# A change to a kernel

A Trainium2 kernel in raw Bass. Each change is traced through the code before it is run; then its result is given, and at the end why.

## The inputs

From the reference program:

~~~python
D_MODEL = 2048
BATCH = 1
SEQ = 256
DEPTH = 1
GRID_W = 64
D_MIX = D_MODEL
NH_A = 4
DH_A = D_MIX // 2 // NH_A
W_A = NH_A * DH_A
NH_B = 8
DH_B = (D_MIX - W_A) // NH_B
W_B = NH_B * DH_B
CHUNK = 64
WIN_ROWS_MAX = 8
WIN_COLS = 16
D_FF = ((8 * D_MODEL // 3 + 255) // 256) * 256
CONV_W = 3
N_MOD = 6
N_GATES = 4 * NH_A
IN_SIZES = (W_A, W_A, W_A, W_A, N_GATES, W_B, W_B, W_B)
IN_COLS = sum(IN_SIZES)
IN_SPLITS = tuple(int(s) for s in np.cumsum(IN_SIZES)[:-1])
EPS = 1e-6
DEPTH_2 = 2
N_MIXERS = 2
N_A = (DEPTH_2 + N_MIXERS - 1) // N_MIXERS
N_B = DEPTH_2 // N_MIXERS
NORM_EPS = 1e-6
SGU_BLOCK = 128
SGU_WIDTH = 2 * D_MODEL
SGU_GROUPS = 16
SGU_GROUP_DIM = SGU_WIDTH // SGU_GROUPS
MLA_HEADS = 16
Q_LORA_RANK = 448
KV_LORA_RANK = 512
QK_NOPE_DIM = 128
QK_ROPE_DIM = 64
V_HEAD_DIM = 128
MLA_WIDTH = MLA_HEADS * V_HEAD_DIM
ROPE_THETA = 10000.0
Q_BLOCK = 128
_drawn_inputs = setup_inputs
def setup_inputs(seed=0):
    out = dict(first_inputs(seed))
    for name, value in second_inputs(seed + 1).items():
        if name != "x":
            out[name + "_2"] = value
    return out
def setup_inputs(seed=0):
    import zlib
    import numpy as np
    out = dict(_drawn_inputs(seed))
    spreads = {}
    factors = {'g_norm1': 8.0,
     'g_head_a': 8.0,
     'rpb': 8.0,
     'g_norm2': 8.0,
     'conv_b': 8.0,
     'ada_b_2': 3.246,
     'post_g_2': 2.752,
     'sgu_norm_g_2': 6.012,
     'sgu_b_s_2': 5.077,
     'mla_q_norm_g_2': 8.0,
     'mla_kv_norm_g_2': 3.817}
    for name, (base, spread) in spreads.items():
        noise = np.random.default_rng([zlib.crc32(name.encode()), seed]).standard_normal(out[name].shape)
        drawn = base * np.exp(spread * noise) if base else spread * noise
        out[name] = __import__('jax').numpy.asarray(drawn.astype(out[name].dtype))
    for name, factor in factors.items():
        out[name] = (out[name] * factor).astype(out[name].dtype)
    return out
~~~

## The kernel

This version passes the check below. Parts that the changes do not touch are left out, as marked.

~~~python
from contextlib import ExitStack
import concourse.bass as bass
import numpy as np
from concourse import mybir
F32 = mybir.dt.float32
F32R = mybir.dt.float32r
ALU = mybir.AluOpType
ACT = mybir.ActivationFunctionType
AX = mybir.AxisListType
P = 128
D = 2048
KC = D // P
T = 256
TT = T // P
WCOLS = 512
PIECE = 2048
SLOTS = 4
HSLOTS = 3
AHEAD = 2
ASLOTS = 4
HBANKS = 4
EPS = 1e-6
NEG = -1e30
NH_A, DH_A = 4, 256
NH_B, DH_B = 8, 128
GRID_W, WIN_COLS = 64, 16
D_FF = 5632
FC = D_FF // P
FH = FC // 2
SGU_W = 4096
SC = SGU_W // P
GROUPS = 16
MH, NOPE, ROPE, VD = 16, 128, 64, 128
QR, KVR = 448, 512
HEADW = NOPE + 2 * ROPE + NOPE
SCALE_A = DH_A ** -0.5
SCALE_B = DH_B ** -0.5
SCALE_M = (NOPE + ROPE) ** -0.5
GROW = 36
GWIDE = 64 + GROW
GPAD = KC * GWIDE + P - GWIDE
COLUMNS = {"ka": (8, 1), "qa": (8, 1), "oa": (8, 1), "qb": (8, 1), "kb": (8, 1), "w_out": (16, 1),
           "w_up0": (2 * FH, 1), "w_down0": (16, 2), "w_up1": (2 * FH, 1), "w_down1": (16, 2), "sgu_e": (6, 1), "sgu_u": (SC - 6, 1),
           "sgu_z": (SC, 1), "lat": (8, 1), "mla_z": (16, 1)}
TOKENS = {"va": 2, "vb": 2, "sgu_v": 8, "sgu_out": 4, "mla_v": 4, "mla_out": 4}
PARTS = {"mla_v": 1, "sgu_out": 8}
HALVED = ["ka", "qa", "qb", "kb", "oa", "w_up0", "w_up1", "sgu_u", "sgu_z", "lat", "mla_z"]
W_IN = ["ka", "qa", "va", "qb", "kb", "vb", "oa"]
STAGES = W_IN + ["w_out", "w_up0", "w_down0", "w_up1", "w_down1", "sgu_e", "sgu_v", "sgu_u", "sgu_z", "sgu_out", "lat", "mla_z",
                 "mla_v", "heads", "mla_out"]
NPIECES, NUSES, PBASE, UBASE, HBASE, TBASE, _q, _u, _h, _t = {}, {}, {}, {}, {}, {}, 0, 0, 0, 0
for _name in STAGES:
    PBASE[_name], UBASE[_name], HBASE[_name], TBASE[_name] = _q, _u, _h, _t
    if _name in COLUMNS:
        NPIECES[_name], NUSES[_name] = COLUMNS[_name][0] * COLUMNS[_name][1], COLUMNS[_name][0]
    elif _name in TOKENS:
        NPIECES[_name], NUSES[_name] = PARTS.get(_name, 4) * TOKENS[_name], TT * TOKENS[_name]
        _t += TOKENS[_name]
    else:
        NPIECES[_name], NUSES[_name] = MH, 0
    _q += NPIECES[_name]
    _u += NUSES[_name]
    _h += NUSES[_name] if _name in HALVED else 0
TOTAL = _q
STAGE_OF = [(n, j) for n in STAGES for j in range(NPIECES[n])]
SH1, SC1, GA1, SH2, SC2, GA2, S0, C0, G0, S1, C1, G1 = range(12)
UNITS = 2
UCOLS = D // UNITS
APIECES = 16
APIECE = D // P // APIECES * UCOLS
QUARTERS = 4
QCOLS = D // QUARTERS
FIRST_PIECES = QUARTERS * KC
K_PE = [[3, 6, 9, 12], [3, 6, 9, 12], [3, 6, 9, 12], [3, 6, 9]]
FIRST_LOADS = [KC + 3, 2 * KC - 1, 2 * KC + 3]
# ... lines 76 to 82 stand in the diff
             ("sgu_u", 0, 26, 20), ("sgu_z", 0, 32, 28), ("sgu_out", 0, 28, 24), ("mla_z", 0, 16, 16)]
ADA_AT, _p = {}, FIRST_PIECES
for _s, _j, _slots, _n in ADA_SPANS:
    for _i in range(_n):
        _at = PBASE[_s] + _j + _i * _slots // _n
        ADA_AT.setdefault(_at, []).append(_p)
        _p += 1
assert _p == 12 * UNITS * APIECES
FOLDS = [(GA1, 1), (SH2, 2), (GA2, 1), (S0, 2), (G0, 1), (S1, 2), (G1, 1)]
FOLD_UNITS = 6
BLOCK = 32
LINE = 16
HSTEP = PIECE + 4 * LINE
CENTRED = {("w_down0", 1), ("w_down1", 1)}
PCOL, _n = {}, 0
for _name, _cols in [("c", KC), ("c2", KC), ("bias", 12 * KC), ("g1", KC), ("ghead", 8), ("g2", KC),
                     ("conv", FC * 4), ("gfinal", KC), ("pre", 2 * KC), ("post", 2 * KC), ("gsgu", SC),
                     ("gq", 4), ("gkv", 4), ("bi", 1)]:
    PCOL[_name] = _n
    _n += _cols
NPAR = _n
PAIRS = KC // 2
NORMS = ["norm2", "final"]
ADDED = {n: (PAIRS - 1) * (i + 1) for i, n in enumerate(NORMS)}
SQUARED = {n: (PAIRS + 1) * (i + 1) for i, n in enumerate(NORMS)}
SUMS = {n: i + 1 for i, n in enumerate(["norm1", "norm2", "final", "finalg", "pre1", "kv", "q"])}
ROUGH = ["norm2", "pre0", "pre1"]
EARLY = {"w_up0": 6, "sgu_e": 6, "lat": 8}
EARLY_OF = {"w_up0": "norm2", "sgu_e": "pre0", "lat": "pre1"}
RW = 2 * T + 4 * LINE
ROUGH_AT = {11: range(0, 3), 12: range(3, 6), 13: range(6, 9), 14: range(9, 12), 15: range(12, 15)}
PARTS_OF = {"norm2": [range(0, 3), range(3, 6), range(6, 9), range(9, 12), range(12, 16), range(0)],
            "pre0": [range(0, 3), range(3, 6), range(6, 9), range(9, 12), range(12, 16), range(0)],
            "pre1": [range(0), range(0, 3), range(3, 5), range(5, 8), range(8, 10), range(10, 13), range(13, 16), range(0)]}
GAP_SPLITS = {"pre1": ("lat", 2)}
H_NORMS = ["norm1", "norm2", "pre0", "pre1"]
A_STEPS = {("va", 7): ("scores", 0), ("qb", 1): ("mix", 0), ("qb", 3): ("norm", 0),
           ("qb", 4): ("scores", 1), ("qb", 6): ("mix", 1), ("kb", 0): ("norm", 1),
           ("kb", 1): ("scores", 2), ("kb", 3): ("mix", 2), ("kb", 5): ("norm", 2),
           ("kb", 6): ("scores", 3), ("vb", 0): ("mix", 3), ("vb", 2): ("norm", 3)}
A_SQUARES = {("qb", 2): 0, ("qb", 7): 1, ("kb", 4): 2, ("vb", 1): 3}
B_WAVES = {("vb", 3): 0, ("vb", 4): 1, ("vb", 5): 2, ("vb", 7): 3, ("oa", 0): 4, ("oa", 1): 5, ("oa", 2): 6, ("oa", 3): 7,
           ("oa", 4): 8, ("oa", 5): 9}
W_IN_PIECES = [(n, j) for n in W_IN for j in range(8)]
class Chain:
    def __init__(self, eng, sem):
        self.eng, self.sem, self.count = eng, sem, 0
    def link(self, ins):
        ins.then_inc(self.sem, 1)
        self.count += 1
        self.eng.wait_ge(self.sem, self.count)
def build(nc, a):
    with ExitStack() as ctx:
        base = (nc.sbuf_base + 63) // 64 * 64
        cursor = [0]
        def at_(name, shape, offset, dt=F32):
            assert base + 4 * (offset + int(np.prod(shape[1:]))) <= nc.sbuf_usable_end, name
            return nc.alloc_sbuf_tensor_at(name, shape, dt, offset=base + 4 * offset)
        def sb(name, shape, dt=F32):
            o = cursor[0]
            cursor[0] += (int(np.prod(shape[1:])) + LINE - 1) // LINE * LINE
            return at_(name, shape, o, dt)
        def high_slot(q):
            return q % HSLOTS * HSTEP + (0 if (STAGE_OF[q][0] in COLUMNS or STAGE_OF[q][0] == "heads") and STAGE_OF[q] not in CENTRED else LINE)
        def raw_(q, n):
            return raw[:, q % SLOTS, 0:n]
        def lo_(q, n):
            return w_lo[:, q % SLOTS, 0:n]
        def hi_(q, n):
            return w_hi[:, high_slot(q):high_slot(q) + n]
        def sem(name):
            return ctx.enter_context(nc.semaphore(name))
        x = sb("x", [P, KC, T])
        o_h = cursor[0]
        h = sb("h", [P, KC, 2 * T], F32R)
        o_raw = cursor[0]
        raw = sb("raw", [P, SLOTS, PIECE])
# ... lines 160 to 184 left out
        nt = sb("nt", [P, 4, T])
# ... lines 186 to 223 left out
        h_sgu = work("h_sgu", [P, KC, 2 * T], 0, F32R)
        v_sgu = at_("v_sgu", [P, TT, SGU_W], o_h)
        gu = work("gu", [P, SC, T], 2 * SGU_W)
        y_of = [at_("y0", [P, KC, 2 * T], o_h, F32R), work("y1", [P, KC, 2 * T], 2 * SGU_W, F32R)]
        stmp = at_("stmp", [P, 2, 2 * T], o_ssq)
        mixw = [at_(f"mixw{s}", [P, 2, 2 * P], o_nt + 512 * s) for s in range(2)] + \
               [work(f"mixw{s}", [P, 2, 2 * P], 16384 + 512 * (s - 2)) for s in (2, 3)]
        ztmp = at_("ztmp", [P, 4, T], o_nt)
        rs1 = at_("rs1", [P, T], o_ssq)
        pre_bufs = [nt[:, 0:2, :], nt[:, 2:4, :], ssq[:, :, :], sqt[:, :, :]]
        y0_tok = work("y0_tok", [P, TT, D], 0)
        sq_out0 = work("sq_out0", [P, WCOLS], 4096)
        diag0 = work("diag0", [P, TT, P], 4608)
        lat = work("lat", [P, 8, T], 0)
        lat_hl = work("lat_hl", [P, 8, 2 * T], 2048, F32R)
        lsq = work("lsq", [P, 8, T], 6144)
        zo = work("zo", [P, MH, T], 8192)
        y_tok = work("y_tok", [P, TT, D], 8192)
        sq_out = work("sq_out", [P, WCOLS], 2048)
        diag = work("diag", [P, TT, P], 2560)
        cst = work("cst", [P, 1024], 16384)
        turn, mask_m, cos, sin = cst[:, 0:256], cst[:, 256:640], cst[0:ROPE, 0:256], cst[0:ROPE, 640:896]
        rot, twice = cst[0:ROPE, 896:1024], cst[ROPE:P, 896:1024]
        kr_both = work("kr_both", [P, T], 13312)
        kr1, kr_sum = kr_both[0:ROPE, :], kr_both[ROPE:P, :]
        kro = work("kro", [P, T], 12288)
        krt = work("krt", [P, T], 12544)[0:ROPE, :]
        hd = [work(f"hd{j}", [P, 1408], o) for j, o in enumerate((0, 6144, 13568, 14976))]
        qn = [b[:, 0:256] for b in hd]
        qr = [b[:, 256:512] for b in hd]
        kn = [b[:, 512:768] for b in hd]
        pr = [b[:, 1024:1408] for b in hd]
        v_lat = [at_(f"v_lat{g}", [P, TT, WCOLS], o) for g, o in enumerate((o_h + 4096, o_h + 5120, o_h + 6144, o_ssq))]
        pt = [work(f"pt{j}", [P, 384], o) for j, o in enumerate((1408, 7552))] + \
             [at_(f"pt{j}", [P, 384], o_nt + 384 * (j - 2)) for j in (2, 3)]
        rough = {"norm2": [work("rough_up", [P, KC, 2 * T + 2 * LINE], 7184, F32R)],
                 "pre0": [at_("rough_sgu0", [P, KC - 2, RW], o_h + 3 * LINE, F32R), work("rough_sgu1", [P, 2, RW], 13360, F32R)],
                 "pre1": [work("rough_lat", [P, KC, RW], 7216, F32R)]}
        early_bias = {"norm2": work("early_bias_up", [P, 8], 7184 + 2 * T + 8),
                      "pre0": at_("early_bias_sgu", [P, 8], o_h + 3 * LINE + 2 * T + 8),
                      "pre1": work("early_bias_lat", [P, 8], 7216 + 2 * T + 8)}
        pm = [ctx.enter_context(nc.psum_tensor(f"pm{b}", [P, 512], F32)) for b in range(2)]
        px = [ctx.enter_context(nc.psum_tensor(f"px{b}", [P, 512], F32)) for b in range(4)]
        pv = ctx.enter_context(nc.psum_tensor("pv", [P, 512], F32))
        ps = ctx.enter_context(nc.psum_tensor("ps", [P, 512], F32))
        ring = [pm[0], pm[1], ps]
        bank_a = [ring[(UBASE["heads"] + j) % 3] for j in range(3)] + [pv]
        pn = px[0]
        const_in = sem("const_in")
        ident_in = sem("ident_in")
        mask_in = sem("mask_in")
        x_in = sem("x_in")
        mix_const_in = sem("mix_const_in")
        wmask_in = sem("wmask_in")
        bias_in = sem("bias_in")
        mla_const_in = sem("mla_const_in")
        hi_ready = sem("hi_ready")
        lo_ready = sem("lo_ready")
        piece_done = sem("piece_done")
        ada_used = sem("ada_used")
        ada_rowed = sem("ada_rowed")
        row_copied = sem("row_copied")
        unit_summed = sem("unit_summed")
        unit_taken = sem("unit_taken")
        sel_in = sem("sel_in")
        fold_summed = sem("fold_summed")
        fold_taken = sem("fold_taken")
        silu_c = sem("silu_c")
        ones_set = sem("ones_set")
        x_sq = sem("x_sq")
        x_sq_taken = sem("x_sq_taken")
        sq_ready = sem("sq_ready")
        sq_added = sem("sq_added")
        pre_sq = sem("pre_sq")
        pre_added = sem("pre_added")
        pre_summed = sem("pre_summed")
        ss_ready = sem("ss_ready")
        ms_ready = sem("ms_ready")
        std_ready = sem("std_ready")
        rstd_ready = sem("rstd_ready")
        xn_ready = sem("xn_ready")
        hh_ready = sem("hh_ready")
        h_ready = sem("h_ready")
        x_ready = sem("x_ready")
        gain_set = sem("gain_set")
        rough_hi = sem("rough_hi")
        rough_ready = sem("rough_ready")
        dve_step = sem("dve_step")
        act_step = sem("act_step")
        gw_hi_ready = sem("gw_hi_ready")
        gw_lo_ready = sem("gw_lo_ready")
        gate_ps = sem("gate_ps")
        gate_rows = sem("gate_rows")
        gate_exp = sem("gate_exp")
        rows_ready = sem("rows_ready")
        bcol_ps = sem("bcol_ps")
        bcol_ready = sem("bcol_ready")
        a_scores = sem("a_scores")
        a_arg = sem("a_arg")
        a_exp = sem("a_exp")
        a_probs = sem("a_probs")
        a_num = sem("a_num")
        a_sq = sem("a_sq")
        ecol_ready = sem("ecol_ready")
        a_hf = sem("a_hf")
        a_diag = sem("a_diag")
        a_turned = sem("a_turned")
        a_ms = sem("a_ms")
        a_std = sem("a_std")
        a_out = sem("a_out")
        a_gated = sem("a_gated")
        mix_ready = sem("mix_ready")
        b_scores = sem("b_scores")
        b_negmax = sem("b_negmax")
        b_exp = sem("b_exp")
        b_probs = sem("b_probs")
        b_pt = sem("b_pt")
        b_ptsb = sem("b_ptsb")
        b_num = sem("b_num")
        b_out = sem("b_out")
        mix_hi = sem("mix_hi")
        half_out = sem("half_out")
        tokens_0 = sem("tokens_0")
        tap_ready = sem("tap_ready")
        conv_ready = sem("conv_ready")
        gelu_ready = sem("gelu_ready")
        glu_ready = sem("glu_ready")
        glu_hi_ready = sem("glu_hi_ready")
        oa_gated = sem("oa_gated")
        gu_ready = sem("gu_ready")
        glu_lo_ready = sem("glu_lo_ready")
        sqg_ready = sem("sqg_ready")
        sqg_added = sem("sqg_added")
        v_mean = sem("v_mean")
        v_sq = sem("v_sq")
        v_var = sem("v_var")
        v_std = sem("v_std")
        v_normed = sem("v_normed")
        vm_ready = sem("vm_ready")
        vm_taken = sem("vm_taken")
        z_silu = sem("z_silu")
        y_ready = sem("y_ready")
        y_hi_ready = sem("y_hi_ready")
        y_lo_ready = sem("y_lo_ready")
        lat_sq = sem("lat_sq")
        lat_added = sem("lat_added")
        lat_normed = sem("lat_normed")
        lat_hi_ready = sem("lat_hi_ready")
        lat_lo_ready = sem("lat_lo_ready")
        kr_rot = sem("kr_rot")
        kr_ready = sem("kr_ready")
        kr_twice = sem("kr_twice")
        kro_ready = sem("kro_ready")
        m_proj = sem("m_proj")
        m_qn = sem("m_qn")
        m_rope = sem("m_rope")
        m_scores = sem("m_scores")
        m_negmax = sem("m_negmax")
        m_exp = sem("m_exp")
        m_probs = sem("m_probs")
        m_pt = sem("m_pt")
        m_ptsb = sem("m_ptsb")
# ... lines 386 to 409 left out
        def mod(v, c):
            c = c + v * KC
            return mods[:, c:c + 1] if isinstance(c, int) else mods[:, bass.ds(c, 1)]
# ... lines 413 to 416 left out
        def whole(ap):
            return ap.bitcast(F32)
# ... lines 419 to 432 left out
        def elems(q):
            stage, j = STAGE_OF[q]
            return {"w_down0": 11 * P, "w_down1": 11 * P, "heads": 4 * HEADW}.get(stage, PIECE)
# ... lines 436 to 462 left out
        def _(sp):
            sp.dma_start(par[:, :], a["par"]).then_inc(const_in, 16)
            sp.dma_start(flat(x[:, :, :]), a["x"]).then_inc(x_in, 16)
            def load_piece(q):
# ... lines 467 to 473 left out
                sp.dma_start(raw_(q, elems(q)), src).then_inc(slot_full[q % SLOTS], 16)
            for p in range(FIRST_PIECES):
# ... lines 476 to 481 left out
                if p in FIRST_LOADS:
                    load_piece(FIRST_LOADS.index(p))
            for q in range(len(FIRST_LOADS), TOTAL):
                load_piece(q)
                if q == len(FIRST_LOADS):
# ... lines 487 to 493 left out
        def _(pe):
# ... lines 495 to 505 left out
            def columns(stage, c, src, need=None, late=None, order=None):
# ... lines 507 to 510 left out
                for part in range(parts):
                    q = piece(stage, c * parts + part)
                    count = elems(q) // P
                    if late is not None:
                        late()
                    pe.wait_ge(lo_ready, q + 1)
                    wh, wl = (halves(w(q, count * P), count) for w in (hi_, lo_))
# ... lines 518 to 526 left out
            def early_tile(stage, c, kc):
                n, q, r = UBASE[stage] + c, piece(stage, c), rough_part(EARLY_OF[stage], kc)
                dst = ring[n % 3]
                if kc == 0:
                    if n >= 3:
                        pe.wait_ge(bank_free[n % 3], n // 3)
                    pe.wait_ge(lo_ready, q + 1)
                wh, wl = (halves(w(q, PIECE), KC) for w in (hi_, lo_))
# ... lines 535 to 541 left out
            def column_pair(stage, src, need):
# ... lines 543 to 545 left out
                pe.wait_ge(lo_ready, q + 2)
                for kc in range(KC):
                    need(kc)
                    hl, hi = src(kc)
                    for c in range(2):
                        dst = ring[(n + c) % 3]
                        wh, wl = (halves(w(q + c, PIECE), KC) for w in (hi_, lo_))
# ... lines 553 to 556 left out
            def tokens(stage, blk, need=None, after=None, src=lambda kc: h[:, kc, :]):
                n, parts = UBASE[stage] + TT * blk, PARTS.get(stage, 4)
                for part in range(parts):
                    q = piece(stage, parts * blk + part)
                    pe.wait_ge(lo_ready, q + 1)
                    wh, wl = (halves(w(q, PIECE), 4) for w in (hi_, lo_))
# ... lines 563 to 624 left out
            def h_needed(norm):
                return lambda kc: pe.wait_ge(h_ready, H_NORMS.index(norm) * KC + kc + 1)
# ... lines 627 to 638 left out
            def gate_part(q):
                pe.wait_ge(gw_lo_ready, 1)
                for kc in range(4 * q, 4 * q + 4):
                    pe.wait_ge(h_ready, kc + 1)
# ... lines 643 to 648 left out
            def column_part(c, q):
                pe.wait_ge(lo_ready, c + 1)
                wh, wl = halves(hi_(c, PIECE), KC), halves(lo_(c, PIECE), KC)
                for kc in range(4 * q, 4 * q + 4):
                    pe.wait_ge(h_ready, kc + 1)
# ... lines 654 to 778 left out
            for part in W_IN:
# ... lines 780 to 782 left out
                else:
                    for c in range(8):
                        if part != "ka" or c >= len(FIRST_LOADS):
# ... lines 786 to 909 left out
            for g in range(TOKENS["mla_v"]):
                n, q = UBASE["mla_v"] + TT * g, piece("mla_v", g)
                pe.wait_ge(lo_ready, q + 1)
                wh, wl = (halves(w(q, PIECE), 4) for w in (hi_, lo_))
# ... lines 914 to 927 left out
            def project(hn, kcs):
                A, B, q = bank_a[hn % HBANKS], px[hn % HBANKS], piece("heads", hn)
                wh, wl = (halves(w(q, 4 * HEADW), 4) for w in (hi_, lo_))
                for kc in kcs:
                    if kc == 0:
# ... lines 933 to 937 left out
                        pe.wait_ge(lo_ready, q + 1)
# ... lines 939 to 1015 left out
        def _(act):
            chain = Chain(act, act_step)
            def split(q):
                if q >= HSLOTS:
                    act.wait_ge(piece_done, q - HSLOTS + 1)
                n = elems(q)
                act.wait_ge(slot_full[q % SLOTS], (q // SLOTS + 1) * 16)
                act.activation(hi_(q, n), raw_(q, n), ACT.Copy).then_inc(hi_ready, 1)
# ... lines 1024 to 1062 left out
            def modulate(norm, shift, chunks=range(KC)):
                k = H_NORMS.index(norm)
                for kc in chunks:
                    act.wait_ge(xn_ready, k * KC + kc + 1)
                    act.activation(h_of(norm)[:, kc, 0:T], nt[:, kc % 4, :], ACT.Identity, bias=mod(shift, kc)).then_inc(hh_ready, 1)
# ... lines 1068 to 1083 left out
            def first_chunks(q):
                act.wait_ge(unit_taken, 2 * q + 2)
                modulate("norm1", SH1, range(4 * q, 4 * q + 4))
# ... lines 1087 to 1317 left out
            act.wait_ge(h_ready, 3 * KC)
# ... lines 1319 to 1401 left out
                act.activation(pre_bufs[p % 4], x[:, 2 * p:2 * p + 2, :], ACT.Square).then_inc(pre_sq, 1)
            root("pre1")
            for c in range(8):
                begin(*("lat", c + 1) if c < 7 else ("mla_z", 0))
                early_shift("lat", c, lat[:, c, :])
                modulate("pre1", S1, PARTS_OF["pre1"][c])
                if c == 0:
                    act.dma_start(cst[:, :], a["mla_cst"]).then_inc(mla_const_in, 16)
            def gate_z(c):
                summed("mla_z", c)
                act.activation(zo[:, c, :], zo[:, c, :], ACT.Silu).then_inc(z_silu, 1)
            for c in range(MH):
                if c:
                    begin("mla_z", c)
                if c == 0:
                    for free, n in last_freed("lat"):
                        act.wait_ge(free, n)
                    for part in range(2):
                        act.activation(lsq[:, 4 * part:4 * part + 4, :], lat[:, 4 * part:4 * part + 4, :], ACT.Square).then_inc(lat_sq, 1)
                if c:
                    gate_z(c - 1)
                first_half("mla_z", c, zo[:, c, :])
                if c in (3, 5):
                    root({3: "kv", 5: "q"}[c])
                if c == 14:
                    act.wait_ge(kr_twice, 1)
                    act.activation(kro[:, :], px[1][:, T:2 * T], ACT.Copy).then_inc(kro_ready, 1)
                if c == 7:
                    for part in range(2):
                        act.wait_ge(lat_normed, part + 1)
                        act.activation(lat_hl[:, 4 * part:4 * part + 4, 0:T], lat[:, 4 * part:4 * part + 4, :], ACT.Copy).then_inc(lat_hi_ready, 1)
            gate_z(MH - 1)
            for g in range(TOKENS["mla_v"]):
                begin("mla_v", g)
                for tt in range(TT):
                    if tt == 0:
                        act.wait_ge(tokens_0, TBASE["mla_v"] + g + 1)
                    else:
                        act.wait_ge(piece_done, piece("mla_v", g + 1))
                    act.activation(v_lat[g][:, tt, :], bank("mla_v", TT * g + tt)[:, :], ACT.Copy).then_inc(freed("mla_v", TT * g + tt)[0], 1)
            def projected(hn):
                j = hn % HBANKS
                act.wait_ge(piece_done, piece("heads", hn + 1))
                act.activation(qn[j], bank_a[j][:, 0:T], ACT.Copy).then_inc(m_qn, 1)
                act.activation(kn[j], px[j][:, 0:T], ACT.Copy).then_inc(m_proj, 1)
            def head_high(hn):
                act.wait_ge(head_free[hn % HBANKS], hn // HBANKS + 1)
                act.activation(h[:, hn, 0:T], zo[:, hn, :], ACT.Copy).then_inc(m_hi, 1)
            def exponents(hn):
                j = hn % HBANKS
                act.wait_ge(m_negmax, hn + 1)
                for lo, tt in ((0, 0), (P, 1)):
                    keys = P * (tt + 1)
                    ex = act.activation(pr[j][:, lo:lo + keys], pr[j][:, lo:lo + keys], ACT.Exp, bias=small_m[j // 2][:, j % 2, 1, tt:tt + 1],
                                        accum_out=small_m[j // 2][:, j % 2, 2, tt:tt + 1])
                ex.then_inc(m_exp, 1)
            def turned(hn):
                j = hn % HBANKS
                act.wait_ge(m_pt, hn + 1)
                act.activation(pt[j][:, :], px[j][:, 0:3 * P], ACT.Copy).then_inc(m_ptsb, 1)
            for s in range(MH + 3):
                if 1 <= s <= MH:
                    projected(s - 1)
                if s < MH:
                    begin("heads", s)
                if s >= 3:
                    head_high(s - 3)
                if 1 <= s <= MH:
                    exponents(s - 1)
                if 2 <= s < MH + 2:
                    turned(s - 2)
                if s >= MH:
                    begin("mla_out", s - MH)
            act.activation(stat[0][:, 11:12], ones[:, 0:1], ACT.Sqrt)
            for blk in range(TOKENS["mla_out"]):
                for j in range(3 if blk == 0 else 0, 4):
                    begin("mla_out", 4 * blk + j)
# ... lines 1479 to 1484 stand in the diff
                pool.tensor_tensor(buf[:, 0, :], buf[:, 0, :], buf[:, 1, :], ALU.add).then_inc(pre_added, 1)
        @block.vector
        def _(dve):
            chain = Chain(dve, dve_step)
            tt_ = dve.tensor_tensor
            ts_ = dve.tensor_scalar
            stt = dve.scalar_tensor_tensor
            def split(q):
                dve.wait_ge(hi_ready, q + 1)
                n = elems(q)
                tt_(lo_(q, n), raw_(q, n), whole(hi_(q, n)),
                    ALU.subtract).then_inc(lo_ready, 1)
            def add_ada(p):
                u, k = divmod(p, APIECES)
                cond, dst = 0 if u < 6 * UNITS else 1, acc[:, :]
                dve.wait_ge(ada_full[p % ASLOTS], p // ASLOTS * 16 + 16 - FIRST_PIECES // 8 * 16)
                w, c = ada[:, p % ASLOTS, :], csil[:, cond, k:k + 1]
                if k == 0:
                    ins = ts_(dst, w, c, None, ALU.mult)
                else:
                    ins = stt(dst, w, c, dst, ALU.mult, ALU.add)
                if k == APIECES - 1:
                    chain.link(ins)
                    turned = ada[:, p % ASLOTS, :]
                    chain.link(dve.transpose(turned, acc[:, :]))
                    ins = dve.tensor_reduce(fold[:, u % FOLD_UNITS, :], turned.rearrange("p (j b) -> p j b", b=BLOCK), AX.X, ALU.add)
                ins.then_inc(ada_used, 1)
                dve.wait_ge(*ada_used_by(p))
            def take_group(n):
                v, count = FOLDS[n]
                cols = slice(v * KC, (v + count) * KC)
                bias = slice(PCOL["bias"] + cols.start, PCOL["bias"] + cols.stop)
                dve.wait_ge(fold_summed, n + 1)
                sums = pv[:, 0:count * D // BLOCK].rearrange("p (c j) -> p c j", j=P // BLOCK)
                for j in range(P // BLOCK):
                    rows = slice(BLOCK * j, BLOCK * (j + 1))
                    ins = tt_(mods[rows, cols], sums[rows, :, j], par[rows, bias], ALU.add)
                ins.then_inc(fold_taken, 1)
                dve.wait_ge(fold_taken, n + 1)
            def take(q, v):
                dve.wait_ge(unit_summed, 2 * q + 2 - v)
                cols = slice(v * KC + 4 * q, v * KC + 4 * q + 4)
                tt_(mods[:, cols], unit_bank[v][:, 0:4], par[:, PCOL["bias"] + cols.start:PCOL["bias"] + cols.stop],
                    ALU.add).then_inc(unit_taken, 1)
                dve.wait_ge(unit_taken, 2 * q + 2 - v)
            def begin(stage, j=0, urgent=None, ahead=True):
                q = piece(stage, j)
                if ahead and q + AHEAD < TOTAL:
                    split(q + AHEAD)
                if urgent is not None:
                    urgent()
                for p in ADA_AT.get(q, ()):
                    add_ada(p)
            def second_half(stage, c, dst):
                dve.wait_ge(half_out, halved(stage, c))
                tt_(dst, dst, bank(stage, c)[:, T:2 * T], ALU.add).then_inc(freed(stage, c)[0], 1)
            def first_piece(q, k):
                p = q * KC + k
                dve.wait_ge(ada_full[p % 8], (p // 8 + 1) * 16)
                dst, c = acc_first[:, q % 2, :], csil[:, 0, k:k + 1]
                if k == 0:
                    ins = ts_(dst, first_buf(p), c, None, ALU.mult)
                else:
                    dve.wait_ge(ada_used, N_DVE[q] + K_DVE[q].index(k))
                    ins = stt(dst, first_buf(p), c, dst, ALU.mult, ALU.add)
                ins.then_inc(ada_used, 1)
            def first_xn(q):
                take(q, 1)
                cols = slice(4 * q, 4 * q + 4)
                chain.link(stt(gain[:, 0, cols], mods[:, SC1 * KC + cols.start:SC1 * KC + cols.stop], 1.0, pcols("g1", 4, 4 * q),
                               ALU.add, ALU.mult))
                if q:
                    dve.wait_ge(h_ready, 4 * q)
                for kc in range(4 * q, 4 * q + 4):
                    stt(nt[:, kc % 4, :], x[:, kc, :], gain[:, 0, kc:kc + 1], rstd[:, :], ALU.mult, ALU.mult).then_inc(xn_ready, 1)
            def first_low(q):
                for kc in range(4 * q, 4 * q + 4):
                    dve.wait_ge(hh_ready, kc + 1)
                    stt(h[:, kc, T:2 * T], nt[:, kc % 4, :], mod(SH1, kc), whole(h[:, kc, 0:T]), ALU.add, ALU.subtract).then_inc(h_ready, 1)
            def clear_squares(*more):
                for buf in more:
                    dve.memset(flat(buf[:, :, :]), 0.0)
                chain.link(dve.memset(flat(ssq[:, :, :]), 0.0))
            def add_squares(name, p):
                dve.wait_ge(sq_ready, p + 1 + SQUARED[name] - (PAIRS + 1))
                tt_(ssq[:, :, :], ssq[:, :, :], sqt[:, :, :], ALU.add).then_inc(sq_added, 1)
            def rsqrt_mean(name, width, half=0, dst=rstd, src=pn):
                dve.wait_ge(ss_ready, SUMS[{"final": "finalg", "kv": "q"}.get(name, name)])
                ts_(rstd[:, :], src[:, half * T:(half + 1) * T], 1.0 / width, EPS, ALU.mult, ALU.add).then_inc(ms_ready, 1)
                dve.wait_ge(std_ready, SUMS[name])
                chain.link(dve.reciprocal(dst[:, :], rstd[:, :]))
            def modulation(norm, g, gc, scale):
                ins = stt(gain[:, H_NORMS.index(norm), :], mods[:, scale * KC:(scale + 1) * KC], 1.0, pcols(g, KC, gc), ALU.add, ALU.mult)
                if norm == "pre0":
                    chain.link(ins)
                    k = H_NORMS.index(norm)
                    ins = tt_(gain[:, k, :], gain[:, k, :], pcols("gfinal", KC), ALU.mult)
                if norm in ROUGH:
                    ins.then_inc(gain_set, 1)
                    dve.wait_ge(gain_set, ROUGH.index(norm) + 1)
                else:
                    chain.link(ins)
            def rough_shift(norm, shift):
                dve.wait_ge(rough_hi, rough_count(norm, -1))
                for r, at, n in rough_shifts(norm):
                    ins = tt_(r[:, :, 2 * T + 1], mods[:, shift * KC + at:shift * KC + at + n], whole(r[:, :, 2 * T]), ALU.subtract)
                ins.then_inc(rough_ready, 1)
            def rough_low(norm, kc):
                k, r = H_NORMS.index(norm), rough_part(norm, kc)
                dve.wait_ge(rough_hi, rough_count(norm, kc))
                stt(r[:, 0:T], x[:, kc, :], gain[:, k, kc:kc + 1], whole(r[:, T:2 * T]), ALU.mult, ALU.subtract).then_inc(rough_ready, 1)
            def early_scale(stage, c, dst):
                dve.wait_ge(piece_done, done(stage, c))
                tt_(dst, bank(stage, c)[:, 0:T], rstd[:, :], ALU.mult)
                dve.tensor_reduce(early_bias[EARLY_OF[stage]][:, c:c + 1], bank(stage, c)[:, T:T + 2], AX.X, ALU.add).then_inc(freed(stage, c)[0], 1)
            def part_scaled(norm, c):
                k, chunks = H_NORMS.index(norm), PARTS_OF[norm][c]
                if chunks and chunks[0]:
                    dve.wait_ge(h_ready, k * KC + chunks[0])
                for kc in chunks:
                    stt(nt[:, kc % 4, :], x[:, kc, :], gain[:, k, kc:kc + 1], rstd[:, :], ALU.mult, ALU.mult).then_inc(xn_ready, 1)
            def part_shifted(norm, c, shift):
                k = H_NORMS.index(norm)
                for kc in PARTS_OF[norm][c]:
                    dve.wait_ge(hh_ready, k * KC + kc + 1)
                    stt(h_of(norm)[:, kc, T:2 * T], nt[:, kc % 4, :], mod(shift, kc), whole(h_of(norm)[:, kc, 0:T]), ALU.add, ALU.subtract).then_inc(h_ready, 1)
            def normed(norm, shift):
                k = H_NORMS.index(norm)
                def xn(kc):
                    stt(nt[:, kc % 4, :], x[:, kc, :], gain[:, k, kc:kc + 1], rstd[:, :], ALU.mult, ALU.mult).then_inc(xn_ready, 1)
                for kc in range(3):
                    xn(kc)
                for kc in range(KC):
                    dve.wait_ge(hh_ready, k * KC + kc + 1)
                    stt(h[:, kc, T:2 * T], nt[:, kc % 4, :], mod(shift, kc), whole(h[:, kc, 0:T]), ALU.add, ALU.subtract).then_inc(h_ready, 1)
                    if kc + 3 < KC:
                        if kc:
                            dve.wait_ge(h_ready, k * KC + kc)
                        xn(kc + 3)
            def residual(stage, c, gate):
                dve.wait_ge(piece_done, done(stage, c))
                xc, src = x[:, c, :], bank(stage, c)
                chain.link(stt(xc, src[:, 0:T], mod(gate, c), xc, ALU.mult, ALU.add))
                stt(xc, src[:, T:2 * T], mod(gate, c), xc, ALU.mult, ALU.add).then_inc(freed(stage, c)[0], 1)
            dve.memset(ones[:, :], 1.0).then_inc(ones_set, 1)
            dve.memset(gates[0:GROW, :, :], 0.0)
            dve.wait_ge(silu_c, 1)
            for q in range(QUARTERS):
                for k in K_DVE[q]:
                    first_piece(q, k)
                    if (q, k) == (0, 10):
                        rsqrt_mean("norm1", D)
                    if (q, k) == (0, 14):
                        dve.wait_ge(gw_hi_ready, 1)
                        tt_(gw_lo[:, :], gw[:, :], whole(gw_hi[:, :]), ALU.subtract).then_inc(gw_lo_ready, 1)
# ... lines 1640 to 1652 stand in the diff
                    dve.wait_ge(gate_ps, 1)
                    chain.link(ts_(gates[G, 0, :], px[0][G, 0:T], pcol("bi", 0, G), None, ALU.add))
                    chain.link(ts_(gates[G, 1, :], px[0][64:GWIDE, 0:T], pcol("bi", 0, slice(64, GWIDE)), None, ALU.add))
                    stt(gates[G, 2, :], gates[G, 1, :], -1.0, gates[G, 1, :], ALU.mult, ALU.min).then_inc(gate_rows, 1)
                elif n == 1:
                    dve.wait_ge(gate_exp, 1)
                    chain.link(stt(gates[G, 1, :], gates[G, 1, :], 0.0, gates[G, 3, :], ALU.min, ALU.subtract))
                    for rows, step in ((slice(0, NH_A), 1), (slice(32, GROW), -1)):
                        chain.link(dve.tensor_tensor_scan(gates[rows, 4, ::step], ones[rows, 0:1].to_broadcast([NH_A, T]),
                                                          gates[rows, 1, ::step], 0.0, ALU.mult, ALU.add))
                    chain.link(tt_(gates[G, 5, :], gates[G, 0, :], gates[G, 4, :], ALU.subtract))
                elif n == 2:
                    for rows, step in ((slice(0, NH_A), 1), (slice(32, GROW), -1)):
                        chain.link(dve.tensor_tensor_scan(gates[rows, 6, ::step], gates[rows, 5, ::step], gates[rows, 5, ::step],
                                                          -3.0e38, ALU.max, ALU.max))
                    chain.link(ts_(neg_rows[G, 0:T], gates[G, 6, :], -1.0, None, ALU.mult))
                    stt(gates[G, 7, :], gates[G, 4, :], -1.0, gates[G, 6, :], ALU.mult, ALU.subtract).then_inc(rows_ready, 1)
                else:
                    dve.wait_ge(bcol_ps, 1)
                    dve.tensor_copy(bcol[:, :, :, :].rearrange("p a b c -> p (a b c)"), px[1][:, 0:4 * GROW]).then_inc(bcol_ready, 1)
            def a_head_scores(hd_):
                dve.wait_ge(a_scores, hd_ + 1)
                if hd_ == 0:
                    dve.wait_ge(mask_in, 16)
                if hd_:
                    dve.wait_ge(a_num, hd_)
                for d in range(2):
                    tt_(halves(decay[:, d, :]), over(px[1 + d][:, 0:T], 2), halves(mask_a[:, d, :]), ALU.add).then_inc(a_arg, 1)
                for d in range(2):
                    dve.wait_ge(a_exp, 2 * hd_ + d + 1)
                    stt(decay[:, d, :], px[0][:, :], SCALE_A, decay[:, d, :], ALU.mult, ALU.mult).then_inc(a_probs, 1)
            def a_head_mix(hd_):
                dve.wait_ge(a_num, hd_ + 1)
                if hd_ == 0:
                    dve.wait_ge(ecol_ready, 1)
                den, bound = halves(px[3][:, 0:4]), bcol[:, 1, :, hd_:hd_ + 33:32]
                norm = halves(small_a[:, 0, :])
                chain.link(stt(norm, den, -1.0, bound, ALU.mult, ALU.max))
                chain.link(tt_(norm, den, norm, ALU.max))
                chain.link(dve.reciprocal(small_a[:, 0, :], small_a[:, 0, :]))
                for tc in range(TT):
                    ins = ts_(hf[:, tc, :], px[1][:, tc * DH_A:(tc + 1) * DH_A], small_a[:, 0, 2 * tc:2 * tc + 1], None, ALU.mult)
                chain.link(ins)
                for tc in range(TT):
                    ins = stt(hf[:, tc, :], px[2][:, tc * DH_A:(tc + 1) * DH_A], small_a[:, 0, 2 * tc + 1:2 * tc + 2], hf[:, tc, :],
                              ALU.mult, ALU.add)
                ins.then_inc(a_hf, 1)
            def a_head_mean(hd_):
                dve.wait_ge(a_sq, hd_ + 1)
                ts_(small_a[:, 2, 0:TT], small_a[:, 1, 0:TT], 1.0 / DH_A, EPS, ALU.mult, ALU.add).then_inc(a_ms, 1)
            def a_head_diagonal(hd_):
                dve.wait_ge(a_std, hd_ + 1)
                chain.link(dve.reciprocal(small_a[:, 3, 0:TT], small_a[:, 2, 0:TT]))
                for tc in range(TT):
                    ins = ts_(diag_a[:, tc, :], ident[:, :], small_a[:, 3, tc:tc + 1], None, ALU.mult)
                ins.then_inc(a_diag, 1)
            def a_head_norm(hd_):
                dve.wait_ge(a_turned, hd_ + 1)
                for ec in range(2):
                    ins = ts_(an[:, 2 * hd_ + ec, :], px[3][:, ec * T:(ec + 1) * T], pcol("ghead", 2 * hd_ + ec), None, ALU.mult)
                ins.then_inc(a_out, 1)
            bias_rows = flat(bias_b[:, :, :])
            def b_scale(hd_):
                j = hd_ % 2
                dve.wait_ge(b_exp, hd_ + 1)
                chain.link(dve.reciprocal(small_b[:, j, 3, :], small_b[:, j, 2, :]))
                for tt in range(TT):
                    ins = ts_(s_b[j][:, tt, :], s_b[j][:, tt, :], small_b[:, j, 3, tt:tt + 1], None, ALU.mult)
                ins.then_inc(b_probs, 1)
            def b_arguments(hd_):
                j = hd_ % 2
                dve.wait_ge(b_scores, hd_ + 1)
                if hd_ >= 2:
                    dve.wait_ge(b_pt, hd_ - 1)
                for tt in range(TT):
                    lo = hd_ * 6 * GRID_W + (2 - 2 * tt) * GRID_W
                    ins = stt(s_b[j][:, tt, :], px[hd_ % 4][:, tt * T:(tt + 1) * T], SCALE_B, bias_rows[:, lo:lo + T],
# ... lines 1730 to 1737 left out
            def mix_low(dst, src, c, n):
                dve.wait_ge(mix_hi, n)
                tt_(dst[:, :, T:2 * T], src[:, c:c + 2, :], whole(dst[:, :, 0:T]), ALU.subtract).then_inc(mix_ready, 1)
# ... lines 1741 to 1803 left out
            def glu_low(k):
                dve.wait_ge(glu_hi_ready, k + 1)
                tt_(glu[:, k % FH, T:2 * T], conv[:, k % 2, :], whole(glu[:, k % FH, 0:T]), ALU.subtract).then_inc(glu_lo_ready, 1)
# ... lines 1807 to 1883 left out
            dve.wait_ge(h_ready, 3 * KC)
# ... lines 1885 to 1936 left out
            def y_low(c):
                dve.wait_ge(y_hi_ready, c + 1)
                tt_(y_part(c)[:, T:2 * T], ztmp[:, c % 4, :], whole(y_part(c)[:, 0:T]), ALU.subtract).then_inc(y_lo_ready, 1)
# ... lines 1940 to 1998 left out
            for c in range(MH):
# ... lines 2000 to 2025 left out
                if c == 7:
                    for part in range(2):
                        k = slice(4 * part, 4 * part + 4)
                        dve.wait_ge(lat_hi_ready, part + 1)
                        tt_(lat_hl[:, k, T:2 * T], lat[:, k, :], whole(lat_hl[:, k, 0:T]), ALU.subtract).then_inc(lat_lo_ready, 1)
# ... lines 2031 to 2045 left out
            def head_low(hn):
                dve.wait_ge(m_hi, hn + 1)
                tt_(h[:, hn, T:2 * T], zo[:, hn, :], whole(h[:, hn, 0:T]), ALU.subtract).then_inc(o_ready, 1)
# ... lines 2049 to 2220 left out
~~~

## The check

Each version is built for the chip and then run in the instruction-level simulator with its race detector on. The run must end, and the outputs must be finite and agree with the reference within bounds. A version can fail by a data race, a semaphore race, a deadlock, NaN or inf, wrong values, a read of memory that it has not written, or a refusal by the build. The simulator fills memory that was never written with NaN and refuses most reads of bytes that still belong to an earlier tile. The race detector takes semaphore waits and drains, with what follows from them, as order. Queue order serves between TensorE's matmuls and transposes, except in the row-tile case below; on another engine it does not order a compute instruction's write after an earlier compute instruction's read, whatever the distance. It also counts as data races, when nothing orders them, two engines on one PSUM bank and 32-partition quadrant, reads included; two matmuls from different row tiles of one tiling mode into one bank and quadrant; and two Pool instructions in which different Q7 cores both read or both write the same 16 partitions, the cores being counted from each operand's start partition. A wait on an engine's compute instruction covers its earlier compute instructions. Most reads of SBUF or PSUM bytes last written under another tensor's name are refused, padding included.

## Change 1, to the kernel above

~~~diff
--- before.py
+++ after.py
@@ -76,7 +76,7 @@
 K_DVE = [[k for k in range(KC) if k not in K_PE[q]] for q in range(QUARTERS)]
 N_PE = [sum(len(K_PE[i]) for i in range(q)) for q in range(QUARTERS + 1)]
 N_DVE = [sum(len(K_DVE[i]) for i in range(q)) for q in range(QUARTERS + 1)]
-FIRST_SPLITS = [(1, 11), (2, 1), (2, 10)]
+FIRST_SPLITS = [(1, 11), (2, 1)]
 FIRST_USED = N_DVE[QUARTERS]
 ADA_SPANS = [("ka", 4, 12, 18), ("va", 0, 8, 14), ("qb", 0, 16, 28), ("vb", 0, 15, 24), ("w_out", 0, 9, 12),
              ("w_up0", 6, 37, 32), ("w_down0", 0, 32, 18), ("w_up1", 0, 44, 42), ("w_down1", 0, 12, 4), ("sgu_v", 0, 32, 40),
@@ -1479,6 +1479,15 @@
                 row_squares("mla_out", sq_out, blk, 8)
         @block.gpsimd
         def _(pool):
+            q = len(FIRST_LOADS) - 1
+            pool.wait_ge(lo_ready, q)
+            pool.wait_ge(hi_ready, q + 1)
+            n = elems(q)
+            pool.tensor_tensor(lo_(q, n), raw_(q, n), whole(hi_(q, n)), ALU.subtract).then_inc(lo_ready, 1)
+            for kc in range(4, 8):
+                pool.wait_ge(hh_ready, kc + 1)
+                pool.scalar_tensor_tensor(h[:, kc, T:2 * T], nt[:, kc % 4, :], mod(SH1, kc), whole(h[:, kc, 0:T]), ALU.add,
+                                          ALU.subtract).then_inc(h_ready, 1)
             for p in range(PAIRS - 1):
                 pool.wait_ge(pre_sq, p + 1)
                 buf = pre_bufs[p % 4]
@@ -1640,13 +1649,14 @@
                     if q and k == 4:
                         first_xn(q - 1)
                         take(q - 1, 0)
-                    if q and k == 7:
+                    if q and q != 2 and k == 7:
                         first_low(q - 1)
                     if (q, k) in FIRST_SPLITS:
                         split(FIRST_SPLITS.index((q, k)))
             first_xn(QUARTERS - 1)
             take(QUARTERS - 1, 0)
             first_low(QUARTERS - 1)
+            dve.wait_ge(lo_ready, len(FIRST_LOADS))
             G = slice(0, GROW)
             def gate_step(n):
                 if n == 0:
~~~

### Trace

1. The diff, hunk by hunk.
 - `FIRST_SPLITS` loses `(2, 10)`: DVE no longer splits piece 2 (`raw`, `w_hi`, `w_lo`, `lo_ready`).
 - Pool gains a piece 2 split: it reads `raw_(2)` and `hi_(2)`, writes `lo_(2)`, waits on `lo_ready` and `hi_ready`, and increments `lo_ready`.
 - Pool gains four `scalar_tensor_tensor` for kc 4..7: they read `nt`, `mods` and the high half of `h`, write its low half, wait on `hh_ready` and increment `h_ready`.
 - DVE skips `first_low(q - 1)` at q=2, which is `first_low(1)`, chunks 4..7.
 - DVE gains `dve.wait_ge(lo_ready, len(FIRST_LOADS))` after `first_low(3)`.

2. Indices of the Pool split. `FIRST_LOADS` has three entries, so q=2. `STAGE_OF[2]` is ("ka", 2) and `elems(2)` is 2048. The operands are `w_lo[:, 2, 0:2048]`, `raw[:, 2, 0:2048]` and `w_hi` from 2*HSTEP. `high_slot` gives offset 0 for a COLUMNS stage, the same slot ACT writes in `split(2)`. Shapes agree at [128, 2048], all in SBUF, and both inputs start at partition 0. No operand is in PSUM, so the Trainium skill's PSUM page, which bars GpSimd from it, raises no objection.

3. Can the `lo_ready` increments of two engines mix? DVE `split(0)` at (1,11) brings 1 and `split(1)` at (2,1) brings 2. Pool waits for 2, then brings 3. DVE's next split follows its wait for 3, so piece 3 brings 4. Every value has one possible source. PE's `pe.wait_ge(lo_ready, c + 1)` with c=2 can be met only by Pool.

4. Who wrote the bytes the Pool split reads? `hi_ready` at 3 means ACT finished `split(2)`, which had waited for `slot_full[2]` at 16. The DMA into `raw` slot 2 and the high half are therefore complete. For reuse, ACT `split(5)` writes high slot 2 after `piece_done` 3, and PE waits for `lo_ready` 3 before consuming piece 2, so Pool's read precedes it. DVE writes `w_lo` slot 2 again for piece 6 after `hi_ready` 7, which ACT gives after `piece_done` 4. The wait in `load_piece` before raw slot 2 is refilled is left out; `lo_ready` keeps its per-piece count, so such a wait means what it did.

5. Can the `h_ready` increments mix? DVE `first_low(0)` at (1,7) gives 1..4. At (2,4), `first_xn(1)` waits for `h_ready` 4 and then writes `nt` for 4..7 with `xn_ready` 5..8. ACT `modulate` waits for `xn_ready` 5 before bringing `hh_ready` to 5. Pool waits for 5, so its increments give 5..8 after all of DVE's four. At (3,4), `first_xn(2)` waits for `h_ready` 8, and `first_low(2)` at (3,7) gives 9..12. The last group gives 13..16. The total is still 16, which `3 * KC` and the other later counts need. PE's wait for kc=4, value 5, can come only from the Pool instruction for chunk 4.

6. Does Pool read `mods` too early? `take(1, 0)` at (2,4) writes columns SH1*KC + 4..7 and brings `unit_taken` to 4. ACT `first_chunks(1)` waits for `unit_taken` 4 before its modulate, and Pool waits for `hh_ready`. The column for kc=4 is written before Pool reads it, through ACT. Later takes and group takes write other columns.

7. Is `nt` overwritten while Pool reads? Kc 4..7 use slots 0..3. The next writer is `first_xn(2)`, which waits for `h_ready` 8 first. The old DVE order needed that wait too, and it now covers all four Pool reads. Much later Pool itself writes `nt` through `pre_bufs` after `pre_sq`. Queue order alone would not protect a write after a read there, but ACT's squares come far downstream of that DVE wait, via `xn_ready` and `h_ready`, so the order carries.

8. The `h` bytes: ACT writes [kc, 0:T] and signals `hh_ready` after it; Pool writes [kc, T:2T], disjoint. PE reads both after `h_ready` kc+1. Both names are `h`. Pool's cores each work on their own 16 partitions, all operands start at partition 0, and neither added Pool form reads what the other wrote, so the skill's GPSIMD warning about consecutive Pool instructions is not met.

9. Can the new order on Pool lock up? Pool must finish the split before chunk 4. It needs DVE `split(1)` at (2,1) and ACT `split(2)`. Neither DVE (2,1) nor (2,4) waits on Pool's results. DVE first needs Pool at (3,4), value 8. If ACT's `split(2)` came after chunk 8's modulate, a cycle would close: xn 9, `h_ready` 8, Pool, `hi_ready` 3. The old DVE program waited for `hi_ready` 3 at (2,10), ahead of `first_xn(2)` at (3,4), so ACT's split cannot need xn 9. The remaining possibility is ACT waiting, before `split(2)`, on PE work that needs `h_ready` 5..8. ACT's exact order there and PE's early schedule are left out; no printed line gives ACT such a dependency.

10. PE in between: `column_part(2, ...)` waits for Pool's 3. Pool needs quarter 1's `hh_ready`, hence `unit_summed` 3 and 4, for its second task. The old version needed those sums at (2,4), before the split at (2,10), so PE could not place a piece 2 wait ahead of them. The split itself now waits on even less.

11. Are the new instructions legal on Pool? `tensor_tensor` already runs on Pool in `pre_added`. `scalar_tensor_tensor` with a [P,1] pointer scalar, an fp32r output and ADD then SUBTRACT is new on this engine. The Trainium skill does not say that GpSimd lacks it, and all operands are SBUF fp32-sized at aligned offsets. The arithmetic is (nt + shift) - high, as on DVE, so the residual keeps its meaning. This stays a residual build risk.

12. Weighing. Each split semaphore has a single ordered source per value, each buffer reuse has a wait covering Pool, and counts are unchanged. The riskiest new access is Pool's read of `nt` slots 0..3 against DVE's next `first_xn(2)`, closed by `dve.wait_ge(h_ready, 4 * q)` with q=2. The chief doubt is acceptance of the Pool `scalar_tensor_tensor`, followed by ACT's unseen order. The forecast is a pass.

Verdict before the run: it passes the check (chance of passing: 78 in 100).

### Result

The version was refused by the build.

~~~text
ValueError: I-18761: Engine Pool is invalid for TensorScalarPtr instruction. Must be DVE. A scalar_tensor_tensor runs only on the Vector engine (DVE), and the compiler refuses the program. Use nc.vector.scalar_tensor_tensor
  line 2228, in kernel: build(nc, args)
  line 1480, in build: @block.gpsimd
  line 1489, in _: pool.scalar_tensor_tensor(h[:, kc, T:2 * T], nt[:, kc % 4, :], mod(SH1, kc), whole(h[:, kc, 0:T]), ALU.add,
~~~

## Trying a fix

Step 11 named this build risk. I-18761 refuses TensorScalarPtr on engine Pool: line 1489 in the file is the added `pool.scalar_tensor_tensor`, traced at step 11. Pool must keep chunks 4..7, so two `tensor_tensor` instructions, with a counted wait between them, have to supply the result.

~~~diff
--- before.py
+++ after.py
@@ -311,4 +311,5 @@
         dve_step = sem("dve_step")
         act_step = sem("act_step")
+        pool_step = sem("pool_step")
         gw_hi_ready = sem("gw_hi_ready")
         gw_lo_ready = sem("gw_lo_ready")
@@ -1480,4 +1481,5 @@
         @block.gpsimd
         def _(pool):
+            chain = Chain(pool, pool_step)
             q = len(FIRST_LOADS) - 1
             pool.wait_ge(lo_ready, q)
@@ -1487,6 +1489,6 @@
             for kc in range(4, 8):
                 pool.wait_ge(hh_ready, kc + 1)
-                pool.scalar_tensor_tensor(h[:, kc, T:2 * T], nt[:, kc % 4, :], mod(SH1, kc), whole(h[:, kc, 0:T]), ALU.add,
-                                          ALU.subtract).then_inc(h_ready, 1)
+                chain.link(pool.tensor_tensor(nt[:, kc % 4, :], nt[:, kc % 4, :], mod(SH1, kc).to_broadcast([P, T]), ALU.add))
+                pool.tensor_tensor(h[:, kc, T:2 * T], nt[:, kc % 4, :], whole(h[:, kc, 0:T]), ALU.subtract).then_inc(h_ready, 1)
             for p in range(PAIRS - 1):
                 pool.wait_ge(pre_sq, p + 1)
~~~

Only `tensor_tensor` remains on Pool. `hh_ready` puts ACT's read before the in-place add into `nt`, `pool_step` orders the add before the subtract, and `h_ready` 8 holds `first_xn(2)` behind both. Each chunk still adds one to `h_ready`. The new risks are the broadcast column on Pool and one more semaphore; the left-out first buffers and ACT order could still hide a second fault. A pass is more likely. Chance of passing: 84 in 100.

The patched version passed the check.

The run confirms that the check accepts `tensor_tensor` on Pool with a broadcast column, and that the patch cures the fault; the patched version was not run on a chip. Piece 2's split and chunks 4..7 stay on Pool, so no part of the change is given up. Each chunk now costs two Pool instructions and a wait between them. "Have to supply" in the cause claims more than the run shows: it proves one sufficient form.

## Why change 1 failed

The build accepts or refuses an instruction form by its engine. The rule comes from the message: `scalar_tensor_tensor` is a form of the Vector engine. Shapes, dtypes and semaphores play no part in the refusal.

Before the change the same arithmetic stood in `first_low` as `stt(...)`, where `stt = dve.scalar_tensor_tensor`, so the engine made it legal there.

On a chip. The build refuses this version, so no program exists and nothing reaches a chip.

The trace in hindsight. Step 11 went wrong. It named the right instruction, but leaned on not having found a bar against it and left the matter as "a residual build risk". The evidence on the page leaned the other way: the `scalar_tensor_tensor` calls printed in the passing kernel are issued through `stt` on DVE. The accepted `pool.tensor_tensor` vouched only for its own form, not for one with a pointer scalar and a second tensor.

Step 12 did name acceptance of the Pool `scalar_tensor_tensor` as the chief doubt, yet it forecast a pass with no evidence that Pool takes the form.

Step 9's account of the wait at (2,10) holds: `FIRST_SPLITS` held `(2, 10)`, so DVE waited for `hi_ready` 3 before (3,4). The patched version keeps the same split, skip and final wait, and the check accepted them.

To carry over. When a change moves an instruction to another engine, check first that its form exists there. The build takes `scalar_tensor_tensor` only on DVE, and an accepted Pool `tensor_tensor` does not vouch for it.
